# A change to a kernel

A Trainium2 kernel in Tile. Each change is traced through the code before it is run; then its result is given, and at the end why.

## The inputs

From the reference program:

~~~python
D_MODEL = 1024
BATCH = 1
SEQ = 1024
DEPTH = 2
GRID_W = 64
CTX_LEN = 256
N_MIXERS = 2
HEAD_DIM = 64
NORM_EPS = 1e-6
ATTN_SCALE = HEAD_DIM ** -0.5
A_HEADS = 16
A_KV_HEADS = 4
A_GROUP = A_HEADS // A_KV_HEADS
A_WIDTH = A_HEADS * HEAD_DIM
A_KV_WIDTH = A_KV_HEADS * HEAD_DIM
A_IN = 2 * A_WIDTH + 2 * A_KV_WIDTH
ROPE_THETA = 10000.0
ROPE_AXIS_DIM = HEAD_DIM // 2
ROPE_HALF = ROPE_AXIS_DIM // 2
Q_BLOCK = 128
B_HEADS = 16
B_WIDTH = B_HEADS * HEAD_DIM
B_IN = 4 * B_WIDTH
WIN_R = 8
WIN_C = 16
N_A_LAYERS = (DEPTH + N_MIXERS - 1) // N_MIXERS
N_B_LAYERS = DEPTH // N_MIXERS
kernel_name = "hybrid_gqa_natten_prefix_dit"
_drawn_inputs = setup_inputs
def setup_inputs(seed: int = 0) -> dict:
    key = jax.random.key(seed)
    ks = jax.random.split(key, 20)
    f32 = jnp.float32
    d = D_MODEL
    nrm = lambda k, shp, s: (jax.random.normal(k, shp, f32) * s)
    return {
        "x": nrm(ks[0], (BATCH, SEQ, d), 1.0),
        "c": nrm(ks[1], (BATCH, d), 1.0),
        "ctx": nrm(ks[2], (BATCH, CTX_LEN, d), 1.0),
        "c_ctx": nrm(ks[3], (d,), 1.0),
        "norm_g": 1.0 + nrm(ks[4], (DEPTH, d), 0.02),
        "w_mod": nrm(ks[5], (DEPTH, d, 3 * d), 0.5 * d ** -0.5),
        "b_mod": nrm(ks[6], (DEPTH, 3 * d), 0.01),
        "a_w_in": nrm(ks[7], (N_A_LAYERS, d, A_IN), d ** -0.5),
        "a_q_norm_g": 1.0 + nrm(ks[8], (N_A_LAYERS, HEAD_DIM), 0.02),
        "a_k_norm_g": 1.0 + nrm(ks[9], (N_A_LAYERS, HEAD_DIM), 0.02),
        "a_w_out": nrm(ks[10], (N_A_LAYERS, A_WIDTH, d), A_WIDTH ** -0.5),
        "b_w_in": nrm(ks[11], (N_B_LAYERS, d, B_IN), d ** -0.5),
        "b_rpb": nrm(ks[12], (N_B_LAYERS, B_HEADS, 2 * WIN_R - 1, 2 * WIN_C - 1), 0.02),
        "b_w_out": nrm(ks[13], (N_B_LAYERS, B_WIDTH, d), B_WIDTH ** -0.5),
        "final_norm_g": 1.0 + nrm(ks[14], (d,), 0.02),
    }
def setup_inputs(seed=0):
    import zlib
    import numpy as np
    out = dict(_drawn_inputs(seed))
    spreads = {}
    factors = {'ctx': 3.171,
     'norm_g': 8.0,
     'b_mod': 8.0,
     'a_q_norm_g': 8.0,
     'a_k_norm_g': 8.0,
     'b_rpb': 59.029,
     'final_norm_g': 8.337}
    for name, (base, spread) in spreads.items():
        noise = np.random.default_rng([zlib.crc32(name.encode()), seed]).standard_normal(out[name].shape)
        drawn = base * np.exp(spread * noise) if base else spread * noise
        out[name] = __import__('jax').numpy.asarray(drawn.astype(out[name].dtype))
    for name, factor in factors.items():
        out[name] = (out[name] * factor).astype(out[name].dtype)
    return out
~~~

## The kernel

This version passes the check below.

~~~python
from contextlib import ExitStack
import numpy as np
import concourse.bass as bass
import concourse.tile as tile
from concourse import mybir
from concourse.masks import make_identity
from concourse._compat import with_exitstack
F32 = mybir.dt.float32
F16 = mybir.dt.float16
BF16 = mybir.dt.bfloat16
AF = mybir.ActivationFunctionType
ALU = mybir.AluOpType
AX = mybir.AxisListType
PSUM = bass.MemoryType.PSUM
DRAM = bass.MemoryType.DRAM
P = 128
D = 1024
KT = D // P
NX = 8
NC = 2
NT = NX + NC
TOK = NT * P
HD = 64
NH = 16
NKV = 4
EPS = 1e-6
WS = 32.0
CSH = 3.0
NEG = -1.0e30
GW, GR = 64, 16
def timeline(items):
    live = [[g, float(a), (float(b) - a) / tot, 0.0] for g, a, b, tot in items]
    while live:
        it = min(live, key=lambda e: e[1] + e[2] * e[3])
        try:
            c = next(it[0])
            it[3] += c
            yield c
        except StopIteration:
            live.remove(it)
def once(f):
    f()
    yield 1.0
def run_all(g):
    for _ in g:
        pass
@with_exitstack
def trunk_kernel(ctx, tc, x, cx, cc, norm_g, b_cols, sel_c, w_mod, b_mod, a_w_in, a_qg, a_kg, a_w_out,
                 b_w_in, rpb, rpbf, b_w_out, fin_g, cos_t, sin_t, mask_q, mask_k, out):
    nc = tc.nc
    V, S, G, T, DM = nc.vector, nc.scalar, nc.gpsimd, nc.tensor, nc.sync
    main = ctx.enter_context(tc.tile_pool(name="main", bufs=1))
    com = ctx.enter_context(tc.tile_pool(name="com", bufs=2))
    dram = ctx.enter_context(tc.tile_pool(name="dram", bufs=1, space=DRAM))
    psum = ctx.enter_context(tc.tile_pool(name="psum", bufs=2, space=PSUM))
    def ps_pj(name, dt=F32, shape=(P, 512)):
        return psum.tile(list(shape), dt, name=name, tag="pj", bufs=2)
    def ps_mx(name, dt=F32, shape=(P, 512)):
        return psum.tile(list(shape), dt, name=name, tag="mx", bufs=2)
    def ps_st(name):
        return psum.tile([P, 512], F32, name=name, tag="st", bufs=2)
    def ps_pv(name):
        return psum.tile([P, 2, 129], F32, name=name, tag="pv", bufs=2)
    start_order = ExitStack()
    start_order.enter_context(tc.manual_schedule(engines={mybir.EngineType.SP}))
    idf = main.tile([P, P], F32, name="idf")
    make_identity(nc, idf)
    id16 = main.tile([P, P], F16, name="id16")
    V.tensor_copy(id16, idf)
    mhalf = main.tile([P, 8], F32, name="mhalf")
    V.memset(mhalf, -0.5)
    cct = main.tile([P, 2 * KT], F32, name="cct")
    DM.dma_start(cct, cc)
    cth = main.tile([P, 2 * KT], F32, name="cth")
    S.activation(cth, cct, AF.Tanh, scale=0.5)
    s2 = main.tile([P, KT, 32], F32, name="s2")
    G.memset(s2, 0.0)
    V.scalar_tensor_tensor(s2[:, :, 0:2], cth.rearrange("p (a b) -> p a b", b=2), 1.0,
                           cct.rearrange("p (a b) -> p a b", b=2), op0=ALU.add, op1=ALU.mult)
    sel = main.tile([P, 2], F32, name="sel")
    DM.dma_start(sel, sel_c)
    ng = main.tile([P, 2, KT], F32, name="ng")
    DM.dma_start(ng, norm_g)
    bsc = main.tile([P, 2, 2, KT], F32, name="bsc")
    DM.dma_start(bsc, b_cols)
    gb = main.tile([P, 2, KT], F32, name="gb")
    V.scalar_tensor_tensor(gb.rearrange("p a b -> p (a b)"), bsc[:, 1].rearrange("p a b -> p (a b)"), 1.0,
                           ng.rearrange("p a b -> p (a b)"), op0=ALU.add, op1=ALU.mult)
    hg = main.tile([P, 2, KT], F32, name="hg")
    V.tensor_scalar_mul(hg, ng, 0.5)
    acol = [main.tile([P, KT, 2], F32, name=f"acol{l}") for l in range(2)]
    scol = [main.tile([P, KT, 2], F32, name=f"scol{l}") for l in range(2)]
    gate_d = dram.tile([2, 2, D], F32, name="gate_d")
    def mod_cols(l, kt, pool=None):
        if pool is not None:
            tiles = []
            for j in range(2):
                wm = pool.tile([P, 4, 2, P], F32, name=f"wm{l}{kt}{j}", tag="wm", bufs=7)
                for r in range(2):
                    a = w_mod[l, 4 * j * P:4 * j * P + P, r * D + kt * P:r * D + kt * P + 1]
                    DM.dma_start(wm[:, :, r, :], bass.AP(a.tensor, a.offset, [[3 * D, P], [P * 3 * D, 4], [1, P]]))
                tiles += [wm[:, d] for d in range(4)]
        else:
            tiles = []
            for j in range(KT // 2):
                st = com.tile([P, 2, 2, P], F32, name=f"wm{l}{kt}{j}", tag="stage", bufs=4)
                for r in range(2):
                    a = w_mod[l, 2 * j * P:2 * j * P + P, r * D + kt * P:r * D + kt * P + 1]
                    DM.dma_start(st[:, :, r, :], bass.AP(a.tensor, a.offset, [[3 * D, P], [P * 3 * D, 2], [1, P]]))
                tiles += [st[:, 0], st[:, 1]]
        ps = ps_mx(f"pm{l}{kt}", shape=(P, 2, P))
        for d in range(KT):
            T.matmul(ps[32 * (d % 4):32 * (d % 4) + 32], s2[:, d, :], tiles[d], start=d < 4, stop=d >= 4)
        row = ap.tile([P, 2, P], F32, name=f"mrow{l}{kt}", tag="mrow", bufs=1)
        V.tensor_copy(row, ps)
        pc = ps_mx(f"pmc{l}{kt}", shape=(P, 2, 2))
        for r in range(2):
            T.matmul(pc[:, r, :], row[:, r, :], sel, start=True, stop=True)
        V.tensor_scalar(acol[l][:, kt, :], pc[:, 1, :], hg[:, l, kt:kt + 1], gb[:, l, kt:kt + 1], op0=ALU.mult,
                        op1=ALU.add)
        V.tensor_scalar(scol[l][:, kt, :], pc[:, 0, :], 0.5, bsc[:, 0, l, kt:kt + 1], op0=ALU.mult, op1=ALU.add)
    def mod_gates(l):
        ps = ps_mx(f"pmg{l}")
        for step in range(KT // 2):
            for j in range(4):
                kt, n = 2 * step + j // 2, j % 2
                st = com.tile([P, 512], F32, name=f"wg{l}{step}{j}", tag="stage", bufs=4)
                DM.dma_start(st, w_mod[l, kt * P:(kt + 1) * P, 2 * D + n * 512:2 * D + n * 512 + 512])
                T.matmul(ps[32 * j:32 * j + 2, :], s2[:, kt, 0:2], st, start=step == 0, stop=step == KT // 2 - 1)
            yield 910
        for j in range(2):
            row = ap.tile([2, 512], F32, name=f"row{l}{j}", tag="row", bufs=2)
            DM.dma_start(row, b_mod[l:l + 1, 2 * D + j * 512:2 * D + j * 512 + 512].broadcast_to([2, 512]))
            for i in range(2):
                V.scalar_tensor_tensor(row, ps[64 * i + 32 * j:64 * i + 32 * j + 2, :], 0.5, row, op0=ALU.mult,
                                       op1=ALU.add)
            V.tensor_scalar_mul(row, row, 1.0 / WS)
            DM.dma_start(gate_d[l, :, j * 512:j * 512 + 512], row)
        yield 100
    def rstd_from(pool, ss, n, mul, add, tag):
        ms = pool.tile([P, 8], F32, name="ms_" + tag, tag="ms" + tag, bufs=2)
        V.tensor_scalar(ms[:, 0:n], ss, mul, add, op0=ALU.mult, op1=ALU.add)
        rs = pool.tile([P, 8], F32, name="rs_" + tag, tag="rs" + tag, bufs=2)
        G.tensor_tensor(rs[:, 0:n], ms[:, 0:n], mhalf[:, 0:n], op=ALU.pow)
        return rs
    def ln_tile(pool, xt, l, s, hi, lo, c0, nm):
        jk = pool.tile([P, D], BF16, name="xj" + nm, tag="xj", bufs=1)
        ss = pool.tile([P, 1], F32, name="lss" + nm, tag="lss", bufs=2)
        S.activation(jk, xt, AF.Square, accum_out=ss)
        rs = rstd_from(pool, ss, 1, 1.0 / D, EPS, "ln")
        V.tensor_scalar_mul(xt, xt, rs[:, 0:1])
        for hf in range(2):
            ps = ps_pj(f"pl{nm}{hf}", shape=(P, 4, P))
            for j in range(4):
                kt = hf * 4 + j
                T.transpose(ps[:, j, :], xt[:, kt * P:(kt + 1) * P], idf)
            tf = pool.tile([P, 4, P], F32, name=f"tf{nm}{hf}", tag="tf", bufs=2)
            for j in range(4):
                kt = hf * 4 + j
                S.activation(tf[:, j, :], ps[:, j, :], AF.Identity, scale=acol[l][:, kt, s:s + 1],
                             bias=scol[l][:, kt, s:s + 1])
            k4 = slice(hf * 4, hf * 4 + 4)
            V.tensor_copy(hi[:, k4, c0:c0 + P], tf)
            V.tensor_tensor(lo[:, k4, c0:c0 + P], tf, hi[:, k4, c0:c0 + P], op=ALU.subtract)
            yield 450
    def load_w(wt, src_ap, kt0, nk, width, nm):
        st = com.tile([P, 512], F32, name="ws" + nm, tag="stage", bufs=4)
        ins = src_ap(st)
        h = wt[:, 0, kt0:kt0 + nk, :].rearrange("p a b -> p (a b)")
        o = wt[:, 1, kt0:kt0 + nk, :].rearrange("p a b -> p (a b)")
        S.activation(h, st, AF.Copy, scale=WS)
        V.scalar_tensor_tensor(o, st, WS, h, op0=ALU.mult, op1=ALU.subtract)
        return ins
    def proj24(ps_out, lhs, rhs):
        n = 0
        for kt in range(KT):
            for a, b in ((0, 0), (0, 1), (1, 0)):
                T.matmul(ps_out, lhs(a, kt), rhs(b, kt), start=n == 0, stop=n == 3 * KT - 1)
                n += 1
    x_hi = main.tile([P, KT, NX * P], F16, name="x_hi", tag="X0")
    x_lo = main.tile([P, KT, NX * P], F16, name="x_lo", tag="X1")
    xstage = [main.tile([P, 4, D], F32, name=f"xstage{j}", tag=f"Y{j}") for j in range(2)]
    tc.swap_default_side()
    ypool = ExitStack()
    yp = ypool.enter_context(tc.tile_pool(name="yp", bufs=1))
    oc_hi = yp.tile([P, KT, NC * P], F16, name="oc_hi")
    oc_lo = yp.tile([P, KT, NC * P], F16, name="oc_lo")
    tc.swap_default_side()
    apool = ExitStack()
    ap = apool.enter_context(tc.tile_pool(name="apool", bufs=1))
    xc_hi = ap.tile([P, KT, NC * P], F16, name="xc_hi")
    xc_lo = ap.tile([P, KT, NC * P], F16, name="xc_lo")
    k1 = ap.tile([P, NKV, TOK], F16, name="k1")
    k2 = ap.tile([P, NKV, TOK], F16, name="k2")
    v1 = ap.tile([P, NT, NKV, 129], F16, name="v1")
    G.memset(k2[64:65], 1.0)
    G.memset(v1[:, :, :, 64:65], 2.0 * WS * WS)
    gcq = ap.tile([P, NX, HD], F32, name="gcq")
    gsq = ap.tile([P, NX, HD], F32, name="gsq")
    gcol = ap.tile([P, HD], F32, name="gq")
    gks = ap.tile([P, HD], F32, name="gk")
    def hA(part, kt, t):
        if t < NX:
            return (x_hi, x_lo)[part][:, kt, t * P:(t + 1) * P]
        return (xc_hi, xc_lo)[part][:, kt, (t - NX) * P:(t - NX + 1) * P]
    def norm_rope_split(pool, psv, nt, nh, t0, gc, gs, gplain, nm):
        n = nt * nh
        qn = pool.tile([P, 4, HD], F32, name="qn" + nm, tag="qb", bufs=2)
        S.copy(qn, psv)
        sq = pool.tile([P, 4, HD], F32, name="sq" + nm, tag="qa", bufs=2)
        G.tensor_tensor(sq, qn, qn, op=ALU.mult)
        ss = pool.tile([P, 4], F32, name="qss" + nm, tag="qss", bufs=2)
        V.tensor_reduce(ss, sq, axis=AX.X, op=ALU.add)
        rs = rstd_from(pool, ss, n, 1.0 / HD, EPS * WS * WS, "q")
        V.tensor_tensor(qn, qn, rs[:, 0:n].unsqueeze(2).broadcast_to([P, n, HD]), op=ALU.mult)
        t1 = pool.tile([P, 4, HD], F32, name="t1" + nm, tag="qa", bufs=2)
        q16 = pool.tile([P, 4, 2, HD], F16, name="q16" + nm, tag="q16", bufs=2)
        if t0 < NX:
            t2 = pool.tile([P, 4, HD], F32, name="t2" + nm, tag="qc", bufs=2)
            gcb = gc[:, t0:t0 + nt].unsqueeze(2).broadcast_to([P, nt, nh, HD])
            V.tensor_tensor(t1.rearrange("p (t h) d -> p t h d", t=nt), qn.rearrange("p (t h) d -> p t h d", t=nt),
                            gcb, op=ALU.mult)
            gsb = gs[:, t0:t0 + nt].unsqueeze(2).broadcast_to([P, nt, nh, HD])
            G.tensor_tensor(t2.rearrange("p (t h) d -> p t h d", t=nt), qn.rearrange("p (t h) d -> p t h d", t=nt),
                            gsb, op=ALU.mult)
            t1v = t1.rearrange("p n (g a k) -> p (n g) a k", a=2, k=16)
            t2v = t2.rearrange("p n (g a k) -> p (n g) a k", a=2, k=16)[:, :, ::-1, :]
            V.tensor_tensor(t1v, t1v, t2v, op=ALU.add)
        else:
            V.tensor_tensor(t1, qn, gplain.unsqueeze(1).broadcast_to([P, n, HD]), op=ALU.mult)
        S.copy(q16[:, :, 0, :], t1)
        V.tensor_tensor(q16[:, :, 1, :], t1, q16[:, :, 0, :], op=ALU.subtract)
        return q16
    lpool = ExitStack()
    lp = lpool.enter_context(tc.tile_pool(name="lpool", bufs=1))
    gck = lp.tile([P, NX, HD], F32, name="gck")
    gsk = lp.tile([P, NX, HD], F32, name="gsk")
    wkv = lp.tile([P, 2, KT, 512], F16, name="wkv")
    def a_src(kt0, nk, ncol):
        starts = ncol
        wd = 512 // (nk * len(starts))
        step = starts[1] - starts[0] if len(starts) > 1 else wd
        def f(st):
            for j in range(nk):
                a = a_w_in[(kt0 + j) * P:(kt0 + j + 1) * P, starts[0]:starts[0] + 1]
                src = bass.AP(a.tensor, a.offset, [[2560, P], [step, len(starts)], [1, wd]])
                ins = DM.dma_start(st[:, j * (512 // nk):(j + 1) * (512 // nk)].rearrange("p (r c) -> p r c", c=wd),
                                   src)
            return ins
        return f
    ct = lp.tile([P, NX, HD], F32, name="ct")
    sn = lp.tile([P, NX, HD], F32, name="sn")
    def load_tables():
        DM.dma_start(ct, cos_t)
        DM.dma_start(sn, sin_t)
        DM.dma_start(gcol, a_qg[0:1, :].broadcast_to([P, HD]))
        DM.dma_start(gks, a_kg[0:1, :].broadcast_to([P, HD]))
        V.tensor_scalar_mul(gcol, gcol, HD ** -0.5)
        for g, c_, s_ in ((gks, gck, gsk), (gcol, gcq, gsq)):
            gv = g.unsqueeze(1).broadcast_to([P, NX, HD])
            G.tensor_tensor(c_, ct, gv, op=ALU.mult)
            G.tensor_tensor(s_, sn, gv, op=ALU.mult)
    xts = {}
    def ln_pre(t):
        xt = xstage[t // 4][:, t % 4] if t < NX else lp.tile([P, D], F32, name=f"xt{t}", tag="xt", bufs=2)
        DM.dma_start(xt, x[t * P:(t + 1) * P, :] if t < NX else cx[(t - NX) * P:(t - NX + 1) * P, :])
        jk = lp.tile([P, D], BF16, name=f"xj{t}", tag="xj", bufs=1)
        ss = lp.tile([P, 1], F32, name=f"xss{t}", tag="lss", bufs=2)
        S.activation(jk, xt, AF.Square, accum_out=ss)
        rs = rstd_from(lp, ss, 1, 1.0 / D, EPS, "ln")
        V.tensor_scalar_mul(xt, xt, rs[:, 0:1])
        xts[t] = xt
    def h_kt(t0, n, kt):
        s, hi, lo, c0 = (0, x_hi, x_lo, t0 * P) if t0 < NX else (1, xc_hi, xc_lo, 0)
        ps = ps_pj(f"pl{t0}{kt}", shape=(P, n, P))
        for j in range(n):
            T.transpose(ps[:, j, :], xts[t0 + j][:, kt * P:(kt + 1) * P], idf)
        tf = lp.tile([P, 4, P], F32, name=f"tf{t0}{kt}", tag="tf", bufs=2)
        S.activation(tf[:, 0:n], ps, AF.Identity, scale=acol[0][:, kt, s:s + 1], bias=scol[0][:, kt, s:s + 1])
        c = slice(c0, c0 + n * P)
        tv = tf[:, 0:n].rearrange("p a b -> p (a b)")
        V.tensor_copy(hi[:, kt, c], tv)
        V.tensor_tensor(lo[:, kt, c], tv, hi[:, kt, c], op=ALU.subtract)
    def kv_mm(ps, t, kt):
        for n, (a, b) in enumerate(((0, 0), (0, 1), (1, 0))):
            T.matmul(ps, hA(a, kt, t), wkv[:, b, kt, :], start=kt == 0 and n == 0, stop=kt == KT - 1 and n == 2)
    def kv_post(ps, t):
        vv = ps[:, 256:512].rearrange("p (h d) -> p h d", d=HD)
        S.copy(v1[:, t, :, 0:HD], vv)
        V.tensor_tensor(v1[:, t, :, 65:129], vv, v1[:, t, :, 0:HD], op=ALU.subtract)
        k16 = norm_rope_split(lp, ps[:, 0:256].rearrange("p (h d) -> p h d", d=HD), 1, NKV, t, gck, gsk, gks,
                              f"k{t}")
        pt = ps_mx(f"pkt{t}", dt=F16, shape=(P, 4, P))
        for g in range(NKV):
            T.transpose(pt[:, g, :], k16[:, g].rearrange("p a d -> p (a d)"), id16)
        c = slice(t * P, (t + 1) * P)
        S.copy(k1[0:64, :, c], pt[0:64])
        V.tensor_copy(k2[0:64, :, c], pt[64:128])
        V.tensor_copy(k1[64:128, :, c], k1[0:64, :, c])
    def ps_kv(t):
        tag = "st" if t % 4 < 2 else "pv"
        return psum.tile([P, 512], F32, name=f"pkv{t}", tag=tag, bufs=2)
    for t in range(4):
        ln_pre(t)
    mod_cols(0, 0, lp)
    banks = {t: ps_kv(t) for t in range(4)}
    for kt in range(KT):
        load_w(wkv, a_src(kt, 1, [1024, 1280]), kt, 1, 512, f"kv{kt}")
        if kt + 1 < KT:
            mod_cols(0, kt + 1, lp)
        if kt >= 4:
            ln_pre(kt)
        if kt == 6:
            load_tables()
        h_kt(0, 4, kt)
        for t in range(4):
            kv_mm(banks[t], t, kt)
    for t in range(8, 10):
        ln_pre(t)
    start_order.close()
    for kt in range(KT):
        h_kt(4, 4, kt)
        if kt % 2:
            kv_post(banks[kt // 2], kt // 2)
    for t in range(4, NT):
        banks[t] = ps_kv(t)
        for kt in range(KT):
            kv_mm(banks[t], t, kt)
        if t < NX:
            for kt in (2 * t - 8, 2 * t - 7):
                h_kt(8, 2, kt)
        kv_post(banks[t], t)
    lpool.close()
    o_hi = main.tile([P, KT, NX * P], F16, name="oa_hi", tag="Y0")
    o_lo = main.tile([P, KT, NX * P], F16, name="oa_lo", tag="Y1")
    apool2 = ExitStack()
    aq = apool2.enter_context(tc.tile_pool(name="aq", bufs=2))
    apool3 = ExitStack()
    aj = apool3.enter_context(tc.tile_pool(name="aj", bufs=2))
    NPAIR = NH // 2
    PT0, PTN = (0, 4, 8), (4, 4, 2)
    pairs = {}
    wa = {}
    hold = {}
    def a_load(u):
        wa[u] = aj.tile([P, 2, KT, 256], F16, name=f"wa{u}", tag="wa", bufs=2)
        for j in range(KT // 2):
            ins = load_w(wa[u], a_src(2 * j, 2, [u * P, 1536 + u * P]), 2 * j, 2, 256, f"a{u}{j}")
            if u == 3:
                hold["dma"] = ins.ins
            yield 1.0
    def a_proj(u, at):
        q16s = {}
        def mm(b):
            wt = wa[u]
            pt_ = b // 2
            if b % 2 == 0:
                n = PTN[pt_]
                pairs[(u, pt_)] = tuple(
                    aq.tile([P, 2, n * P], F16, name=f"{w}{u}{pt_}", tag=f"{w}{pt_}", bufs=2) for w in ("q1", "q2")
                ) + (aq.tile([P, n, P], F32, name=f"sz{u}{pt_}", tag=f"sz{pt_}", bufs=2),
                     [aq.tile([P, 4, 3], F32, name=f"mxp{u}{pt_}{i}", tag=f"mxp{i}", bufs=3) for i in range(2)])
            sz = pairs[(u, pt_)][2]
            ps = ps_pj(f"pa{u}{b}", shape=(P, 2, 2, P))
            for i in range(2):
                t = 2 * b + i
                n = 0
                for kt in range(KT):
                    for a, w in ((0, 0), (0, 1), (1, 0)):
                        T.matmul(ps[:, :, i, :], hA(a, kt, t), wt[:, w, kt, :], start=n == 0, stop=n == 3 * KT - 1)
                        n += 1
                        if n % 3 == 0:
                            yield 320
            q16s[b] = norm_rope_split(aj, ps[:, 0].rearrange("p t (h d) -> p (t h) d", d=HD), 2, 2, 2 * b, gcq, gsq,
                                      gcol, f"q{u}{b}")
            th = aj.tile([P, 2 * P], F32, name=f"th{u}{b}", tag="th", bufs=2)
            zf = ps[:, 1].rearrange("p t f -> p (t f)")
            S.activation(th, zf, AF.Tanh, scale=0.5 / WS)
            o = 2 * (b % 2)
            V.scalar_tensor_tensor(sz[:, o:o + 2].rearrange("p t f -> p (t f)"), th, 1.0, zf, op0=ALU.add,
                                   op1=ALU.mult)
        def post(b):
            q1, q2 = pairs[(u, b // 2)][0:2]
            pt = ps_mx(f"pqt{u}{b}", dt=F16, shape=(P, 4, P))
            for j in range(4):
                T.transpose(pt[:, j, :], q16s[b][:, j].rearrange("p a d -> p (a d)"), id16)
            c = slice((b % 2) * 256, (b % 2) * 256 + 256)
            S.copy(q1[:, :, c].rearrange("p h (t q) -> p h t q", q=P), pt.rearrange("p (t h) q -> p h t q", h=2))
            V.tensor_copy(q2[0:64, :, c], q1[0:64, :, c])
            yield 220
        def mgen(b):
            q1, _, _, mxs = pairs[(u, b // 2)]
            g = u // 2
            for i in range(2):
                if b < NX // 2:
                    for t in (2 * (b % 2), 2 * (b % 2) + 1):
                        for ch in range(2):
                            pm = ps_mx(f"pm{u}{b}{i}{t}{ch}")
                            T.matmul(pm, q1[0:64, i, t * P:(t + 1) * P], k1[0:64, g, ch * 512:(ch + 1) * 512],
                                     start=True, stop=True)
                            V.tensor_reduce(mxs[i][:, t, ch:ch + 1], pm, axis=AX.X, op=ALU.max)
                            yield 220
                pm = ps_mx(f"pmc{u}{b}{i}", shape=(P, 2, 256))
                t0 = 2 * (b % 2)
                for j in range(2):
                    T.matmul(pm[:, j, :], q1[0:64, i, (t0 + j) * P:(t0 + j + 1) * P], k1[0:64, g, NX * P:TOK],
                             start=True, stop=True)
                V.tensor_reduce(mxs[i][:, t0:t0 + 2, 2], pm, axis=AX.X, op=ALU.max)
                yield 220
        def rows(pt_):
            q2, mxs = pairs[(u, pt_)][1], pairs[(u, pt_)][3]
            n = PTN[pt_]
            for i in range(2):
                if pt_ < 2:
                    mx = aq.tile([P, 4], F32, name=f"mx{u}{pt_}{i}", tag="mxa", bufs=2)
                    V.tensor_reduce(mx, mxs[i], axis=AX.X, op=ALU.max)
                else:
                    mx = mxs[i][:, :, 2]
                nm16 = aq.tile([P, 4], F16, name=f"nm{u}{pt_}{i}", tag="nm", bufs=2)
                V.tensor_scalar(nm16[:, 0:n], mx[:, 0:n], -1.0, CSH, op0=ALU.mult, op1=ALU.add)
                put_rows(nm16, q2, i, n, f"{u}{pt_}{i}")
                yield 200
        items = []
        for b in range(NT // 2):
            v = at + 0.2 * b
            items.append((mm(b), v, v + 0.2, 5120))
            items.append((post(b), v + 0.29, v + 0.30, 220))
            m = 2200 if b < 4 else 440
            items.append((mgen(b), v + 0.31, v + 0.31 + 0.2 * m / 2200, m))
            if b in (1, 3, 4):
                v += 0.52 if b < 4 else 0.36
                items.append((rows(b // 2), v, v + 0.02, 400))
        return items
    def put_rows(nm16, q2, i, ntile, nm):
        for c0 in range(0, ntile, 4):
            n = min(4, ntile - c0)
            pr = ps_mx(f"pr{nm}{c0}")
            for j in range(n):
                T.matmul(pr[64:65, j * P:(j + 1) * P], nm16[:, c0 + j:c0 + j + 1], id16, start=True, stop=True)
            S.copy(q2[64:65, i, c0 * P:(c0 + n) * P], pr[64:65, 0:n * P])
    def o_evict(pool, pv, og, ot, sz, t0, i, nm):
        oc = pool.tile([P, 2, HD], F32, name="oc" + nm, tag="oc", bufs=2)
        S.copy(oc, pv[:, :, 65:129])
        rs = pool.tile([P, 2], F32, name="ors" + nm, tag="ors", bufs=2)
        V.reciprocal(rs, pv[:, :, 64])
        V.tensor_tensor(oc, pv[:, :, 0:HD], oc, op=ALU.add)
        for t in range(2):
            V.scalar_tensor_tensor(og[:, ot + t, i * HD:(i + 1) * HD], oc[:, t], rs[:, t:t + 1],
                                   sz[:, t0 + t, i * HD:(i + 1) * HD], op0=ALU.mult, op1=ALU.mult)
    nsplit = [0]
    def p_split(hi, lo, p32, every=7):
        nsplit[0] += 1
        eng = V if nsplit[0] % every == 0 else G
        eng.tensor_tensor(lo, p32, hi, op=ALU.subtract)
    def pv_mm(pvs, hi, lo, rhs_hl, rhs_h, n, first, last):
        for t in range(n):
            o = pvs[t // 2]
            T.matmul(o[:, t % 2, :], hi[:, t * P:(t + 1) * P], rhs_hl, start=first and t % 2 == 0, stop=False)
            T.matmul(o[:, t % 2, 0:65], lo[:, t * P:(t + 1) * P], rhs_h, start=False, stop=last and t % 2 == 1)
    def o_out(og, n, hi, lo, u, c0, nm):
        po = psum.tile([P, 4, P], F32, name="po" + nm, tag="pv", bufs=2)
        for t in range(n):
            T.transpose(po[:, t, :], og[:, t, :], idf)
        c = slice(c0, c0 + n * P)
        pf = po[:, 0:n].rearrange("p t q -> p (t q)")
        S.copy(hi[:, u, c], pf)
        V.tensor_tensor(lo[:, u, c], pf, hi[:, u, c], op=ALU.subtract)
    og_t = {}
    def a_att(u, pt_):
        q1, q2, sz, _ = pairs[(u, pt_)]
        g = u // 2
        n = PTN[pt_]
        pend = []
        def flush(lag):
            while len(pend) > lag:
                pend.pop(0)()
        def p_tiles(st, nm):
            ph = aq.tile([P, 512], F16, name="ph" + nm, tag="ph", bufs=5)
            S.activation(ph, st, AF.Exp)
            p32 = aq.tile([P, 512], F32, name="pf" + nm, tag="pf", bufs=3)
            S.activation(p32, st, AF.Exp)
            pl = aq.tile([P, 512], F16, name="pl" + nm, tag="pl", bufs=5)
            p_split(ph, pl, p32, 7 if u < 7 else 2)
            return ph, pl
        og = aq.tile([P, 4, P], F32, name=f"og{u}{pt_}", tag="og", bufs=2)
        for i in range(2):
            pvs = [ps_pv(f"pv{u}{i}{pt_}{j}") for j in range(n // 2)]
            if pt_ < 2:
                for kt in range(NT):
                    st = ps_st(f"st{u}{i}{pt_}{kt}")
                    kc = slice(kt * P, (kt + 1) * P)
                    T.matmul(st, k1[:, g, kc], q1[:, i, :], start=True, stop=False)
                    T.matmul(st, k2[0:65, g, kc], q2[0:65, i, :], start=False, stop=True)
                    ph, pl = p_tiles(st, f"{u}{i}{pt_}{kt}")
                    pend.append(lambda pvs=pvs, ph=ph, pl=pl, kt=kt: pv_mm(
                        pvs, ph, pl, v1[:, kt, g, :], v1[:, kt, g, 0:65], 4, kt == 0, kt == NT - 1))
                    flush(3)
                    yield 800
            else:
                st = ps_st(f"stc{u}{i}")
                for j in range(2):
                    kc = slice((NX + j) * P, (NX + j + 1) * P)
                    o = st[:, j * 256:(j + 1) * 256]
                    T.matmul(o, k1[:, g, kc], q1[:, i, :], start=True, stop=False)
                    T.matmul(o, k2[0:65, g, kc], q2[0:65, i, :], start=False, stop=True)
                ph, pl = p_tiles(st, f"c{u}{i}")
                def cpv(pvs=pvs, ph=ph, pl=pl):
                    for j in range(2):
                        c = slice(j * 256, (j + 1) * 256)
                        pv_mm(pvs, ph[:, c], pl[:, c], v1[:, NX + j, g, :], v1[:, NX + j, g, 0:65], 2, j == 0, j == 1)
                pend.append(cpv)
                yield 800
            def fin(pvs=pvs, i=i):
                for j, pv in enumerate(pvs):
                    o_evict(aq, pv, og, 2 * j, sz, 2 * j, i, f"{u}{i}{pt_}{j}")
                if i == 1:
                    if pt_ < 2:
                        o_out(og, 4, o_hi, o_lo, u, pt_ * 512, f"{u}{pt_}")
                    else:
                        o_out(og, 2, oc_hi, oc_lo, u, 0, f"{u}c")
            pend.append(fin)
        flush(0)
        yield 800
    wout = {}
    def load_wout(src, nm):
        ws = []
        wout[nm] = ws
        for hf in range(2):
            w = main.tile([P, 2, KT, 512], F16, name=f"wo{nm}{hf}", tag=f"X{hf}")
            ws.append(w)
            for kt in range(KT):
                def f(st, kt=kt, hf=hf):
                    DM.dma_start(st, src[kt * P:(kt + 1) * P, hf * 512:(hf + 1) * 512])
                load_w(w, f, kt, 1, 512, f"o{nm}{kt}{hf}")
                yield 100
    run_all(a_load(0))
    PSH = 0.47
    first = 0.75
    items = a_proj(0, -first)
    items.append((a_load(1), -0.5, -0.2, 4))
    for u in range(NPAIR):
        for pt_, v, c in ((0, u, 16800), (1, u + PSH, 16800), (2, u + 2 * PSH, 2400)):
            items.append((a_att(u, pt_), v, v + (PSH if pt_ < 2 else 1 - 2 * PSH), c))
        if u + 1 < NPAIR:
            items += a_proj(u + 1, u + 1 - first)
        if u + 2 < NPAIR:
            items.append((a_load(u + 2), u + 0.5, u + 0.95, 4))
    items.append((mod_gates(0), 0.1, 0.4, 3740))
    items.append((mod_gates(1), 1.1, 1.4, 3740))
    for kt in range(KT):
        v = 2.1 + 0.5 * kt + (0.0 if kt % 2 == 0 else -0.1)
        items.append((once(lambda kt=kt: mod_cols(1, kt)), v, v + 0.01, 1))
    opool = ExitStack()
    x1_d = dram.tile([NX * P, D], F32, name="x1_d")
    gts, x1s, ops = {}, {}, {}
    def open_out():
        apool3.close()
        tc.swap_default_side()
        ops["op"] = opool.enter_context(tc.tile_pool(name="opool", bufs=1))
        tc.swap_default_side()
    def a_out(t, halves=(0, 1), tag="st"):
        op = ops["op"]
        s = 0 if t < NX else 1
        if s not in gts:
            gts[s] = op.tile([P, D], F32, name=f"gt{s}", tag="gt", bufs=1)
            DM.dma_start(gts[s], gate_d[0, s:s + 1, :].broadcast_to([P, D]))
        if t not in x1s:
            xt = op.tile([P, D], F32, name=f"xr{t}", tag="xt", bufs=1 if t < 4 else 1)
            DM.dma_start(xt, x[t * P:(t + 1) * P, :] if t < NX else cx[(t - NX) * P:(t - NX + 1) * P, :])
            x1s[t] = (op.tile([P, D], F32, name=f"x1{t}", tag="x1", bufs=4), xt)
        x1, xt = x1s[t]
        oh, ol = (o_hi, o_lo) if t < NX else (oc_hi, oc_lo)
        c = slice(t * P, (t + 1) * P) if t < NX else slice((t - NX) * P, (t - NX + 1) * P)
        for hf in halves:
            ps = psum.tile([P, 512], F32, name=f"poa{t}{hf}", tag=tag, bufs=2)
            hc = slice(hf * 512, (hf + 1) * 512)
            w = wout["a"][hf]
            n = 0
            for kt in range(KT):
                for a, b in ((0, 0), (0, 1), (1, 0)):
                    T.matmul(ps, (oh, ol)[a][:, kt, c], w[:, b, kt, :], start=n == 0, stop=n == 3 * KT - 1)
                    n += 1
                yield 640
            V.tensor_tensor(x1[:, hc], ps, gts[s][:, hc], op=ALU.mult)
            G.tensor_tensor(x1[:, hc], x1[:, hc], xt[:, hc], op=ALU.add)
        if t < NX and halves[-1] == 1:
            DM.dma_start(x1_d[t * P:(t + 1) * P, :], x1)
    items.append((load_wout(a_w_out, "a"), 7.3, 7.47, 1600))
    items.append((once(open_out), 7.471, 7.48, 1))
    for t in range(4):
        items.append((a_out(t, tag="pj"), 7.5 + 0.25 * t, 7.75 + 0.25 * t, 10240))
    run_all(timeline(items))
    apool2.close()
    apool.close()
    bpool = ctx.enter_context(tc.tile_pool(name="bpool", bufs=1))
    hb_hi = bpool.tile([P, KT, TOK], F16, name="hb_hi")
    hb_lo = bpool.tile([P, KT, TOK], F16, name="hb_lo")
    tc.swap_default_side()
    lnpool = ExitStack()
    lnp = lnpool.enter_context(tc.tile_pool(name="lnpool", bufs=1))
    tc.swap_default_side()
    def b_ln(t):
        yield from ln_tile(lnp, x1s[t][0], 1, 0 if t < NX else 1, hb_hi, hb_lo, t * P, f"b{t}")
    for step in ("l0", "l1", "o4", "l2", "l3", "o5", "l4", "o6", "l5", "o7", "l6", "o80", "o90", "l7", "o81", "l8",
                 "o91", "l9"):
        t = int(step[1])
        if step[0] == "l":
            run_all(b_ln(t))
        elif len(step) == 2:
            run_all(a_out(t))
        else:
            run_all(a_out(t, (int(step[2]),), "st" if t == 8 else "pv"))
    lnpool.close()
    opool.close()
    ypool.close()
    bl = ctx.enter_context(tc.tile_pool(name="bl", bufs=1))
    tc.swap_default_side()
    bq = ctx.enter_context(tc.tile_pool(name="bq", bufs=2))
    mq = bl.tile([P, 5, P], BF16, name="mq")
    mk = bl.tile([P, 5, P], BF16, name="mk")
    DM.dma_start(mq, mask_q)
    DM.dma_start(mk, mask_k)
    ob_hi = main.tile([P, KT, NX * P], F16, name="ob_hi", tag="Y0")
    ob_lo = main.tile([P, KT, NX * P], F16, name="ob_lo", tag="Y1")
    toe = []
    for nm, src in (("q", rpb), ("k", rpbf)):
        td = dram.tile([GR, NH, 31, GR], F32, name="toe" + nm)
        with tc.issue_after(hold["dma"]):
            for r in range(GR):
                a = bass.AP(src.tensor, src.offset + 15 - r, [[31 * 31, NH], [31, 31], [1, GR]])
                DM.dma_start(td[r], a)
        toe.append(td)
    bpairs = {}
    tabs = {}
    hb = (hb_hi, hb_lo)
    def b_table(h, w):
        td, mk_, nm = ((toe[0], mq, "q"), (toe[1], mk, "k"))[w]
        tb = bl.tile([P, 5, P], F32, name=f"tb{nm}{h}", tag="tb" + nm, bufs=2)
        tabs[(h, w)] = tb
        flat = tb[:, 1:4].rearrange("p a b -> p (a b)")
        for c in range(8):
            DM.dma_start(flat[c * GR:(c + 1) * GR, :],
                         td[:, h].rearrange("r e k -> r (e k)")[:, (7 - c) * GR:(7 - c) * GR + 384])
        G.tensor_tensor(tb[:, 0], tb[:, 1], mk_[:, 0], op=ALU.add)
        G.tensor_tensor(tb[:, 4], tb[:, 3], mk_[:, 4], op=ALU.add)
        G.tensor_tensor(tb[:, 1:4], tb[:, 1:4], mk_[:, 1:4], op=ALU.add)
    wb = {}
    def b_load(u):
        wb[u] = main.tile([P, 2, KT, 512], F16, name=f"wb{u}", tag=f"X{u % 2}")
        for kt in range(KT):
            def src(st, kt=kt):
                a = b_w_in[kt * P:(kt + 1) * P, u * P:u * P + 1]
                DM.dma_start(st.rearrange("p (r c) -> p r c", c=P),
                             bass.AP(a.tensor, a.offset, [[4 * D, P], [D, 4], [1, P]]))
            load_w(wb[u], src, kt, 1, 512, f"b{u}{kt}")
            yield 1.0
    def b_qk(u):
        wt = wb[u]
        q1 = bq.tile([P, 2, NX * P], F16, name=f"bq1{u}", tag="q1")
        q2 = bq.tile([P, 2, NX * P], F16, name=f"bq2{u}", tag="q2")
        k1_ = bq.tile([P, 2, TOK], F16, name=f"bk1{u}", tag="k1")
        k2_ = bq.tile([P, 2, TOK], F16, name=f"bk2{u}", tag="k2")
        v1_ = bq.tile([P, NT, 2, 129], F16, name=f"bv1{u}", tag="v1")
        sz = bq.tile([P, NX, P], F32, name=f"bsz{u}", tag="sz")
        bpairs[u] = (q1, q2, k1_, k2_, v1_, sz)
        G.memset(k2_[64:65], 1.0)
        G.memset(v1_[:, :, :, 64:65], 2.0 * WS * WS)
        for which in range(2):
            for c0, n in ((0, 512), (512, 512)) + (((1024, 256),) if which else ()):
                ps = ps_pj(f"pb{u}{which}{c0}")
                m = 0
                for kt in range(KT):
                    for a, b in ((0, 0), (0, 1), (1, 0)):
                        T.matmul(ps[:, 0:n], wt[:, a, kt, which * P:(which + 1) * P], hb[b][:, kt, c0:c0 + n],
                                 start=m == 0, stop=m == 3 * KT - 1)
                        m += 1
                        if m % 3 == 0:
                            yield 640 * n / 512
                for i in range(2):
                    src = ps[i * 64:(i + 1) * 64, 0:n]
                    cs = slice(c0, c0 + n)
                    if which == 0:
                        sc = HD ** -0.5 / WS
                        S.activation(q1[0:64, i, cs], src, AF.Copy, scale=sc)
                        V.scalar_tensor_tensor(q1[64:128, i, cs], src, sc, q1[0:64, i, cs], op0=ALU.mult,
                                               op1=ALU.subtract)
                        V.tensor_copy(q2[0:64, i, cs], q1[0:64, i, cs])
                    else:
                        S.activation(k1_[0:64, i, cs], src, AF.Copy, scale=1.0 / WS)
                        V.scalar_tensor_tensor(k2_[0:64, i, cs], src, 1.0 / WS, k1_[0:64, i, cs], op0=ALU.mult,
                                               op1=ALU.subtract)
                        V.tensor_copy(k1_[64:128, i, cs], k1_[0:64, i, cs])
    def b_vz(u):
        wt = wb[u]
        v1_, sz = bpairs[u][4:6]
        for b in range(NT // 2):
            ps = ps_pj(f"pvz{u}{b}", shape=(P, 2, 2, P))
            for j in range(2):
                t = 2 * b + j
                m = 0
                for kt in range(KT):
                    for a, w in ((0, 0), (0, 1), (1, 0)):
                        if b < NX // 2:
                            T.matmul(ps[:, :, j, :], hb[a][:, kt, t * P:(t + 1) * P], wt[:, w, kt, 256:512],
                                     start=m == 0, stop=m == 3 * KT - 1)
                        else:
                            T.matmul(ps[:, 0, j, :], hb[a][:, kt, t * P:(t + 1) * P], wt[:, w, kt, 256:384],
                                     start=m == 0, stop=m == 3 * KT - 1)
                        m += 1
                        if m % 3 == 0:
                            yield 320
            for j in range(2):
                vv = ps[:, 0, j].rearrange("p (h d) -> p h d", d=HD)
                S.copy(v1_[:, 2 * b + j, :, 0:HD], vv)
                V.tensor_tensor(v1_[:, 2 * b + j, :, 65:129], vv, v1_[:, 2 * b + j, :, 0:HD], op=ALU.subtract)
            if b < NX // 2:
                th = bq.tile([P, 2 * P], F32, name=f"bth{u}{b}", tag="th", bufs=1)
                zf = ps[:, 1].rearrange("p t f -> p (t f)")
                S.activation(th, zf, AF.Tanh, scale=0.5 / WS)
                V.scalar_tensor_tensor(sz[:, 2 * b:2 * b + 2].rearrange("p t f -> p (t f)"), th, 1.0, zf,
                                       op0=ALU.add, op1=ALU.mult)
    def b_max(u, i):
        q1, q2, k1_, k2_, v1_, sz = bpairs[u]
        tq = tabs[(2 * u + i, 0)]
        mn = bl.tile([P, NX], F32, name=f"bmn{u}{i}", tag="bmn", bufs=2)
        mc = bl.tile([P, NX], F32, name=f"bmc{u}{i}", tag="bmc", bufs=2)
        for t in range(NX):
            lo_, hi_ = max(0, t - 1), min(NX, t + 2)
            n = hi_ - lo_
            pm = ps_mx(f"bpm{u}{i}{t}", shape=(P, 4, P))
            T.matmul(pm[:, 0:n].rearrange("p a b -> p (a b)"), q1[0:64, i, t * P:(t + 1) * P],
                     k1_[0:64, i, lo_ * P:hi_ * P], start=True, stop=True)
            tsel = tq[:, 2:5:2] if t == 0 else (tq[:, 0:3:2] if t == NX - 1 else tq[:, 1:4])
            jk = bl.tile([P, 3, P], BF16, name=f"jk{u}{i}{t}", tag="jk", bufs=1)
            V.tensor_tensor_reduce(jk[:, 0:n], pm[:, 0:n], tsel, op0=ALU.add, op1=ALU.max, scale=1.0,
                                   scalar=-3.0e38, accum_out=mn[:, t:t + 1])
            yield 170
            if t % 2:
                pm = ps_mx(f"bpc{u}{i}{t}", shape=(P, 2, 256))
                for j in range(2):
                    T.matmul(pm[:, j, :], q1[0:64, i, (t - 1 + j) * P:(t + j) * P], k1_[0:64, i, NX * P:TOK],
                             start=True, stop=True)
                V.tensor_reduce(mc[:, t - 1:t + 1], pm, axis=AX.X, op=ALU.max)
                yield 220
        V.tensor_tensor(mn, mn, mc, op=ALU.max)
        nm16 = bl.tile([P, NX], F16, name=f"bnm{u}{i}", tag="bnm", bufs=2)
        V.tensor_scalar(nm16, mn, -1.0, CSH, op0=ALU.mult, op1=ALU.add)
        put_rows(nm16, q2, i, NX, f"b{u}{i}")
        yield 300
    def b_att(u, i):
        q1, q2, k1_, k2_, v1_, sz = bpairs[u]
        tk = tabs[(2 * u + i, 1)]
        pend = []
        def flush(lag):
            while len(pend) > lag:
                pend.pop(0)()
        def s_block(kt, qc, n, nm):
            st = ps_st(nm)
            kc = slice(kt * P, (kt + 1) * P)
            T.matmul(st[:, 0:n], k1_[:, i, kc], q1[:, i, qc], start=True, stop=False)
            T.matmul(st[:, 0:n], k2_[0:65, i, kc], q2[0:65, i, qc], start=False, stop=True)
            return st
        pn = {}
        for hf in range(2):
            pvs = [ps_pv(f"bpv{u}{i}{hf}{j}") for j in range(2)]
            if i == 0:
                og_t[hf] = bl.tile([P, 4, P], F32, name=f"bog{u}{hf}", tag=f"og{hf}", bufs=1)
            og = og_t[hf]
            for j in range(2):
                st = s_block(NX + j, slice(hf * 512, (hf + 1) * 512), 512, f"bsc{u}{i}{hf}{j}")
                nm = f"{u}{i}{hf}{j}"
                ch = bl.tile([P, 512], F16, name="bch" + nm, tag="ch", bufs=2)
                S.activation(ch, st, AF.Exp)
                cf = bl.tile([P, 512], F32, name="bcf" + nm, tag="cf", bufs=2)
                S.activation(cf, st, AF.Exp)
                cl = bl.tile([P, 512], F16, name="bcl" + nm, tag="cl", bufs=2)
                p_split(ch, cl, cf)
                pend.append(lambda pvs=pvs, ch=ch, cl=cl, j=j: pv_mm(
                    pvs, ch, cl, v1_[:, NX + j, i, :], v1_[:, NX + j, i, 0:65], 4, j == 0, False))
                flush(2)
                yield 850
            for kt in (range(0, 5) if hf == 0 else range(5, 8)):
                lo_, hi_ = max(0, kt - 1), min(NX, kt + 2)
                m = hi_ - lo_
                n = m * P
                st = s_block(kt, slice(lo_ * P, hi_ * P), n, f"bsn{u}{i}{kt}")
                nm = f"{u}{i}{kt}"
                pb = bl.tile([P, 3, P], F32, name="bpn" + nm, tag="pn", bufs=2)
                sv = st[:, 0:n].rearrange("p (a b) -> p a b", b=P)
                if kt == 0:
                    V.tensor_tensor(pb[:, 0:2], sv, tk[:, 2:4], op=ALU.add)
                elif kt == 1:
                    V.tensor_tensor(pb[:, 0:3:2], sv[:, 0:3:2], tk[:, 0:4:3], op=ALU.add)
                    V.tensor_tensor(pb[:, 1], sv[:, 1], tk[:, 2], op=ALU.add)
                elif kt == 6:
                    V.tensor_tensor(pb[:, 0:3:2], sv[:, 0:3:2], tk[:, 1:5:3], op=ALU.add)
                    V.tensor_tensor(pb[:, 1], sv[:, 1], tk[:, 2], op=ALU.add)
                elif kt == 7:
                    V.tensor_tensor(pb[:, 0:2], sv, tk[:, 1:3], op=ALU.add)
                else:
                    V.tensor_tensor(pb, sv, tk[:, 1:4], op=ALU.add)
                ph = bl.tile([P, 3, P], F16, name="bph" + nm, tag="pnh", bufs=5)
                S.activation(ph[:, 0:m], pb[:, 0:m], AF.Exp)
                S.activation(pb[:, 0:m], pb[:, 0:m], AF.Exp)
                pl = bl.tile([P, 3, P], F16, name="bpl" + nm, tag="pnl", bufs=5)
                p_split(ph[:, 0:m], pl[:, 0:m], pb[:, 0:m])
                pn[kt] = (ph, pl, lo_)
                yield 320
            def fin(pvs=pvs, og=og, hf=hf):
                for j in range(2):
                    t0 = hf * 4 + 2 * j
                    todo = [(kt, t) for kt in range(NX) for t in range(2) if abs(kt - (t0 + t)) <= 1]
                    for x_, (kt, t) in enumerate(todo):
                        ph, pl, l_ = pn[kt]
                        b_ = t0 + t - l_
                        T.matmul(pvs[j][:, t, :], ph[:, b_, :], v1_[:, kt, i, :], start=False, stop=False)
                        T.matmul(pvs[j][:, t, 0:65], pl[:, b_, :], v1_[:, kt, i, 0:65], start=False,
                                 stop=x_ == len(todo) - 1)
                    o_evict(bl, pvs[j], og, 2 * j, sz, t0, i, f"b{u}{i}{hf}{j}")
                if i == 1:
                    o_out(og, 4, ob_hi, ob_lo, u, hf * 512, f"b{u}{hf}")
            pend.append(fin)
        flush(0)
        yield 2000
    C_QK, C_VZ, C_BM = 40 * 640 - 8 * 320, 8 * 10 * 320 * 3 // 3, 8 * 170 + 4 * 220 + 300
    def b_proj(u):
        return timeline([(b_qk(u), 0, 0.47, 23040), (b_vz(u), 0.47, 1, 25600),
                         (b_max(u, 0), 0.53, 0.76, C_BM), (b_max(u, 1), 0.76, 0.99, C_BM)])
    C_BP = 23040 + 25600 + 2 * C_BM
    C_BA = 4 * 850 + 8 * 320 + 2000
    for h in range(2):
        b_table(h, 0)
    run_all(b_load(0))
    run_all(timeline([(b_proj(0), 0, 1, C_BP), (b_load(1), 0.2, 0.6, 8),
                      (once(lambda: b_table(0, 1)), 0.8, 0.9, 1), (once(lambda: b_table(1, 1)), 0.85, 0.9, 1)]))
    items = []
    for u in range(NPAIR):
        items.append((b_att(u, 0), u, u + 0.5, C_BA))
        items.append((b_att(u, 1), u + 0.5, u + 1, C_BA))
        if u + 1 < NPAIR:
            items.append((b_proj(u + 1), u - (0.08 if u else 0), u + 0.92, C_BP))
            for i in range(2):
                h = 2 * (u + 1) + i
                items.append((once(lambda h=h: b_table(h, 0)), u + 0.05 + 0.03 * i, u + 1, 1))
                items.append((once(lambda h=h: b_table(h, 1)), u + (0.55, 1.01)[i], u + 2, 1))
        if u + 2 < NPAIR:
            items.append((b_load(u + 2), u + 0.02, u + 0.45, 8))
    items.append((load_wout(b_w_out, "b"), 7.0, 7.5, 800))
    run_all(timeline(items))
    fp = bl
    g1 = bq.tile([P, D], F32, name="g1", tag="sz")
    DM.dma_start(g1, gate_d[1, 0:1, :].broadcast_to([P, D]))
    fg = bq.tile([P, D], F32, name="fg", tag="sz")
    DM.dma_start(fg, fin_g.broadcast_to([P, D]))
    for t in range(NX):
        xt = bq.tile([P, D], F32, name=f"xf{t}", tag="k1")
        DM.dma_start(xt, x1_d[t * P:(t + 1) * P, :])
        x2 = bq.tile([P, D], F32, name=f"x2{t}", tag="k2")
        c = slice(t * P, (t + 1) * P)
        for hf in range(2):
            ps = ps_st(f"pob{t}{hf}")
            hc = slice(hf * 512, (hf + 1) * 512)
            proj24(ps, lambda a, kt: (ob_hi, ob_lo)[a][:, kt, c], lambda b, kt: wout["b"][hf][:, b, kt, :])
            V.tensor_tensor(x2[:, hc], ps, g1[:, hc], op=ALU.mult)
            G.tensor_tensor(x2[:, hc], x2[:, hc], xt[:, hc], op=ALU.add)
        ot = bq.tile([P, D], F32, name=f"ot{t}", tag="v1")
        ss = fp.tile([P, 1], F32, name=f"fss{t}", tag="fss", bufs=2)
        S.activation(ot, x2, AF.Square, accum_out=ss)
        rs = rstd_from(fp, ss, 1, 1.0 / D, EPS, "fin")
        V.scalar_tensor_tensor(ot, x2, rs[:, 0:1], fg, op0=ALU.mult, op1=ALU.mult)
        DM.dma_start(out[t * P:(t + 1) * P, :], ot)
def _tables():
    idx = np.arange(GW * GR)
    col, row = idx // GR, idx % GR
    inv = (np.float32(10000.0) ** (-np.arange(0, 32, 2, dtype=np.float32) / np.float32(32))).astype(np.float32)
    ang = np.stack([row.astype(np.float32)[:, None] * inv, col.astype(np.float32)[:, None] * inv], 1)
    cos, sin = np.cos(ang), np.sin(ang)
    c64 = np.stack([cos, cos], 2).reshape(-1, HD)
    s64 = np.stack([sin, -sin], 2).reshape(-1, HD)
    lay = lambda a: np.ascontiguousarray(a.reshape(NX, P, HD).transpose(1, 0, 2)).astype(np.float32)
    p = np.arange(P)
    c_, r_ = p // GR, p % GR
    r0 = np.clip(r_ - 4, 0, 8)
    rowok = (r_[None, :] >= r0[:, None]) & (r_[None, :] < r0[:, None] + 8)
    lt = c_[None, :] < c_[:, None]
    q = np.zeros((P, 5, P), bool)
    q[:, 0] = rowok
    q[:, 1] = rowok & ~lt
    q[:, 2] = rowok
    q[:, 3] = rowok & lt
    q[:, 4] = rowok
    k = np.zeros((P, 5, P), bool)
    k[:, 0] = rowok.T
    k[:, 1] = (rowok & lt).T
    k[:, 2] = rowok.T
    k[:, 3] = (rowok & ~lt).T
    k[:, 4] = rowok.T
    import ml_dtypes
    m = lambda b: np.where(b, 0.0, NEG).astype(ml_dtypes.bfloat16)
    return lay(c64), lay(s64), m(q), m(k)
def kernel(**inputs):
    import concourse.bacc as _bacc
    import concourse.tile as _tile
    from concourse import mybir as _mybir
    from concourse.bass_utils import run_bass_kernel_spmd as _run
    i = {k: np.asarray(v) for k, v in inputs.items()}
    cos_t, sin_t, mask_q, mask_k = _tables()
    rp = np.pad(i["b_rpb"][0].transpose(0, 2, 1), ((0, 0), (0, 0), (8, 8)))
    arrs = {
        "x": i["x"][0].reshape(GR, GW, D).transpose(1, 0, 2).reshape(GR * GW, D),
        "cx": i["ctx"][0],
        "cc": np.stack([i["c"][0], i["c_ctx"]], -1).reshape(KT, P, 2).transpose(1, 0, 2).reshape(P, 2 * KT),
        "norm_g": i["norm_g"].reshape(2, KT, P).transpose(2, 0, 1),
        "b_cols": i["b_mod"][:, 0:2 * D].reshape(2, 2, KT, P).transpose(3, 1, 0, 2),
        "sel_c": (np.arange(P)[:, None] % 32 == np.arange(2)[None, :]).astype(np.float32),
        "w_mod": i["w_mod"],
        "b_mod": i["b_mod"],
        "a_w_in": i["a_w_in"][0],
        "a_qg": i["a_q_norm_g"],
        "a_kg": i["a_k_norm_g"],
        "a_w_out": i["a_w_out"][0],
        "b_w_in": i["b_w_in"][0],
        "rpb": rp,
        "rpbf": rp[:, ::-1, ::-1],
        "b_w_out": i["b_w_out"][0],
        "fin_g": i["final_norm_g"][None, :],
        "cos_t": cos_t,
        "sin_t": sin_t,
        "mask_q": mask_q,
        "mask_k": mask_k,
    }
    nc = _bacc.Bacc("TRN2", target_bir_lowering=False, num_devices=1)
    arrays, args = {}, []
    for name, a in arrs.items():
        a = np.ascontiguousarray(a)
        arrays[f"in_{name}"] = a
        args.append(nc.dram_tensor(f"in_{name}", a.shape, _mybir.dt.from_np(a.dtype), kind="ExternalInput").ap())
    args.append(nc.dram_tensor("out_0", (GR * GW, D), _mybir.dt.float32, kind="ExternalOutput").ap())
    with _tile.TileContext(nc, schedule_with_timeline_sim=True) as tc:
        trunk_kernel(tc, *args)
    r = _run(nc, [arrays], core_ids=[0])
    o = np.asarray(r.results[0]["out_0"])
    return np.ascontiguousarray(o.reshape(GW, GR, D).transpose(1, 0, 2)).reshape(1, GR * GW, D)
~~~

## The check

Each version is built for the chip and then run in the instruction-level simulator with its race detector on. The run must end, and the outputs must be finite and agree with the reference within bounds. A version can fail by a data race, a semaphore race, a deadlock, NaN or inf, wrong values, a read of memory that it has not written, or a refusal by the build. The simulator fills memory that was never written with NaN and refuses most reads of bytes that still belong to an earlier tile. Tile gives a tile its slot at its first write; tiles of one tag take their slots in the order in which the code first writes them, while other ready work may be reordered; a deadlock over slots is found when the kernel is built.

## Change 1, to the kernel above

~~~diff
--- before.py
+++ after.py
@@ -535,16 +535,19 @@
                 yield 100
     run_all(a_load(0))
     PSH = 0.47
-    first = 0.75
-    items = a_proj(0, -first)
-    items.append((a_load(1), -0.5, -0.2, 4))
+    AT = [u - (0.75, 0.75, 0.75, 0.75, 0.8, 0.9, 1.0, 1.2)[u] for u in range(NPAIR)]
+    items = []
     for u in range(NPAIR):
-        for pt_, v, c in ((0, u, 16800), (1, u + PSH, 16800), (2, u + 2 * PSH, 2400)):
-            items.append((a_att(u, pt_), v, v + (PSH if pt_ < 2 else 1 - 2 * PSH), c))
-        if u + 1 < NPAIR:
-            items += a_proj(u + 1, u + 1 - first)
-        if u + 2 < NPAIR:
-            items.append((a_load(u + 2), u + 0.5, u + 0.95, 4))
+        if u < NPAIR - 2:
+            w = ((0, u, u + PSH, 16800), (1, u + PSH, u + 2 * PSH, 16800), (2, u + 2 * PSH, u + 1, 2400))
+        else:
+            v = 0.5 * (u - NPAIR + 2)
+            w = ((0, 6 + v, 6.5 + v, 16800), (1, 7 + v, 7.47 + v, 16800), (2, 7.47 + v, 7.5 + v, 2400))
+        for pt_, v0, v1_, c in w:
+            items.append((a_att(u, pt_), v0, v1_, c))
+        items += a_proj(u, AT[u])
+        if u:
+            items.append((a_load(u), AT[u - 1] + 0.05, AT[u - 1] + 0.5, 4))
     items.append((mod_gates(0), 0.1, 0.4, 3740))
     items.append((mod_gates(1), 1.1, 1.4, 3740))
     for kt in range(KT):
@@ -585,10 +588,10 @@
             G.tensor_tensor(x1[:, hc], x1[:, hc], xt[:, hc], op=ALU.add)
         if t < NX and halves[-1] == 1:
             DM.dma_start(x1_d[t * P:(t + 1) * P, :], x1)
-    items.append((load_wout(a_w_out, "a"), 7.3, 7.47, 1600))
-    items.append((once(open_out), 7.471, 7.48, 1))
+    items.append((load_wout(a_w_out, "a"), 6.85, 7.0, 1600))
+    items.append((once(open_out), 7.01, 7.02, 1))
     for t in range(4):
-        items.append((a_out(t, tag="pj"), 7.5 + 0.25 * t, 7.75 + 0.25 * t, 10240))
+        items.append((a_out(t, tag="pj"), 7.1 + 0.25 * t, 7.35 + 0.25 * t, 10240))
     run_all(timeline(items))
     apool2.close()
     apool.close()
~~~

### Trace

1. The diff, hunk by hunk.
 - Hunk 1, `AT = [...]`: one start per pair for `a_proj`: -0.75, 0.25, 1.25, 2.25, 3.2, 4.1, 5.0, 5.8. It moves matmuls into PSUM tag `pj`, and writes to `q1`, `q2`, `sz`, `mxp`, `q16`.
 - Hunk 1, attention windows: u<6 keep their windows. For u=6, v=0: pt 0 at 6.0 to 6.5, pt 1 at 7.0 to 7.47, pt 2 at 7.47 to 7.5. For u=7, v=0.5: pt 0 at 6.5 to 7.0, pt 1 at 7.5 to 7.97, pt 2 at 7.97 to 8.0. These use PSUM tags `st`, `pv` and SBUF `ph`, `pl`, `og`.
 - Hunk 1, `a_load(u)` now at `AT[u - 1] + 0.05` to `+ 0.5`: tag `wa` (2 slots), tag `stage` (4 slots).
 - Hunk 2: `load_wout` at 6.85 to 7.0 (tags `X0`, `X1`), `open_out` at 7.01 (closes `apool3`, opens `opool`), `a_out` t=0..3 from 7.1 in steps of 0.25 (tag `pj`).
 No shape, operand or engine changes. Only the order in which `timeline` issues the pieces moves.

2. The meaning of the order. `timeline` always takes `min(live, key=lambda e: e[1] + e[2] * e[3])`, so a piece is traced at start plus its fraction done. Tile takes dependencies from that traced order: a read is ordered after writes traced before it, and a write traced later is ordered after the read. Thus a reader must be traced after its writer.

3. `load_wout` and the X slots. Question: is `x_hi` still read after 6.85? It is read by `hA` for t<8, that is `mm(0)` to `mm(3)`. For u=7, `mm(3)` runs from 5.8+0.6=6.4 to 6.6. `mm(4)` reads `xc_hi`. The last read is traced at about 6.6, so X0 and X1 are free for release. Closed.

4. `open_out` at 7.01 closes `aj`. Users of `aj`: the last `a_load(7)` runs 5.05 to 5.5; `mm(4)` of u=7 ends at 6.6+0.2=6.8 with its `norm_rope_split`; `post(4)` reads `q16s[4]` at 6.6+0.29=6.89. All are traced before 7.01. Closed by `items.append((post(b), v + 0.29, v + 0.30, 220))`.

5. `a_out` t=0..3 reads `o_hi[:, kt, 0:512]` for all kt 0..7, so it needs `o_out` of pt 0 for every u. For u=7 the generator yields 20 times 800 =16000, then `flush(0)` traces `fin` at 6.5 + 0.5*16000/16800 = 6.976. `wout["a"]` has both halves by 7.0. The first `a_out` is at 7.1. Closed for order.

6. `wa` slots. `wa[u]` takes the slot of `wa[u-2]`, whose last read is at AT[u-2]+1.0. For u=2: 0.30 against 0.25. For u=5: 3.25 against 3.25. For u=6: 4.15 against 4.2. For u=7: 5.05 against 5.1. So for u=6 the first write of `wa[6]` is traced while `mm(4)` of u=4 still has matmuls to come. Is that a cycle? The remaining matmuls of `mm(4)` write a PSUM tile already begun and read `wa[4]` and `xc_hi`; they need no `stage` slot and nothing from `wa[6]`. The write of `wa[6]` waits for their end, while other ready work may pass it. No cycle is visible.

7. `pj` and `q16` under overlapping projections. From 5.8 to 6.0 `mm(4)` of u=6 and `mm(0)` of u=7 run together: two `pj` tiles, two slots, and `mm(3)` of u=6 ended at 5.8. `q16`: the tiles of (6,3), (6,4), (7,0) come in turn; (6,3) is read by `post(3)` at 5.6+0.29=5.89, before (7,0) is written at 6.0. (7,1) at 6.2 needs (6,4), read at 6.09. Closed.

8. `q1`, `q2`, `sz`, two slots per pt. The tiles of u=7 take those of u=5. `att(5,0)` ends at 5.47 and the first `post(0)` of u=7 is at 6.09; pt 1 and pt 2 of u=5 end at 5.94 and 6.0, before their successors. `mxp` has three slots per i; `rows` of u=6 reads (6,0) at 5.72, and `mgen(0)` of u=7 writes from 6.11. Closed.

9. Attention against its producers, for the moved windows. `a_att` reads `q2[0:65, i, :]` in `T.matmul(st, k2[0:65, g, kc], q2[0:65, i, :], start=False, stop=True)`. Rows 0 to 63 come from `post`; row 64 comes only from `S.copy(q2[64:65, i, c0 * P:(c0 + n) * P], pr[64:65, 0:n * P])` in `put_rows`, called by `rows`.
 - Before the change: `rows` of pt 0 is at u-0.75+0.2+0.52 = u-0.03, before `att` at u.
 - u=4: 3.2+0.72=3.92, before 4. u=5: 4.1+0.72=4.82, before 5. u=6: 5.0+0.72=5.72, before 6.0.
 - u=7: `v = at + 0.2 * b` gives 5.8+0.2=6.0 for b=1, and `v += 0.52` gives 6.52. `att(7,0)` starts at 6.5.
 Is row 64 written by then? At key 6.5 `timeline` takes `a_att(7, 0)`, since `rows` has key 6.52. The first trip, i=0 and kt=0, traces both score matmuls, so row 64 of `q2` is read, all 512 columns. The second trip has key 6.5+0.5*800/16800 = 6.524. Only at 6.52 does `rows` trace the copy for i=0, and at 6.53 for i=1.
 So the kt=0 read has no writer traced before it. The later copy to row 64 depends on that read as a write after a read, so it cannot repair it.

10. The contents of row 64 at that moment. The `q2` tile for (7,0) got its slot at `V.tensor_copy(q2[0:64, :, c], q1[0:64, :, c])`, which leaves partition 64 alone. No memset of `q2` exists; `G.memset(k2[64:65], 1.0)` is on the key side only. The slot last held `q2` of u=5 pt 0, so those bytes are that earlier tile's row. The simulator refuses such a read.

11. Neighbouring reads. `q1` rows for pt 0 of u=7 come from `post(0)` at 6.09 and `post(1)` at 6.29, both before 6.5. `sz` of pt 0 is complete at 6.2. For pt 1 of u=7, `rows` is at 6.4+0.52=6.92, before 7.5; for pt 2 it is at 6.6+0.36=6.96, before 7.97. For u=6 pt 1, 5.0+0.6+0.52=6.12, before 7.0. Only the first block of (7,0) is early.

12. Weighing. The X slots, the pool closing and the `wa` overlap close. The read of `q2[64:65, 0, :]` by the first score matmul of pair 7, part 0, happens before its only writer is traced, on every schedule, because the key 6.5 is below 6.52. The forecast is a read of memory that the tile never wrote and that still holds another tile's row. Wrong scores would follow if the run went on, but the read comes first.

Verdict before the run: it reads memory that it has not written, or goes out of bounds (chance of passing: 4 in 100).

### Result

The version read memory that it had not written, or went out of bounds.

~~~text
RuntimeError: Attempt to read data for sbuf tensor q270_10393 (id: 1669) accessed memory that's potentially conflicting with
  - q250_7720 (line 360, id: 1249)
~~~

## Trying a fix

Step 9 found this fault: q270_10393 is `q2` of pair 7, part 0. Step 10 found q250_7720, pair 5's tile, whose row still fills the slot. Part 0 must start after 6.53, when `rows` traces its second copy; moving only its window leaves the projections alone.

~~~diff
--- before.py
+++ after.py
@@ -543,5 +543,5 @@
         else:
             v = 0.5 * (u - NPAIR + 2)
-            w = ((0, 6 + v, 6.5 + v, 16800), (1, 7 + v, 7.47 + v, 16800), (2, 7.47 + v, 7.5 + v, 2400))
+            w = ((0, 6.05 + v, 6.5 + v, 16800), (1, 7 + v, 7.47 + v, 16800), (2, 7.47 + v, 7.5 + v, 2400))
         for pt_, v0, v1_, c in w:
             items.append((a_att(u, pt_), v0, v1_, c))
~~~

Pair 7, part 0 now starts at 6.55, after both row copies at 6.52 and 6.53. Its flush comes at 6.55 + 0.45*16000/16800 = 6.979, before part 1 of pair 6 at 7.0 and `a_out` at 7.1. Pair 6 starts at 6.05, long after its rows at 5.72, and flushes by 6.479. No tile or slot is added. The remaining risk is a second fault behind the first, chiefly in the overlapping `wa` slots or the earlier `opool`. Chance of passing: 88 in 100.

The patched version passed the check.

The run confirms the new order on the simulator, not on a chip. The patch cures the fault; it gives up 0.05 of both early windows. "moving only its window" is false: `6.05 + v` also moves pair 6's. "must start after 6.53" is false too: the i=0 copy at 6.52 binds, since i=1 is first read ten trips, more than 0.2, after the start. An `AT[7]` below 5.78 would also put the i=0 copy before the key 6.5.

## Why change 1 failed

The rule is this: Tile orders a read only after writes traced earlier, and `timeline` traces the smaller key first. Before the change, `rows` of part 0 stood 0.03 ahead of its attention for every pair. A chip would likely be harmed too (not run): the kt=0 block would add pair 5's negated maximum where the other blocks of i=0 add pair 7's.

The trace in hindsight. The forecast was right, and step 9 decided it: with the next trip at about 6.524, only the kt=0 block of i=0 is early. Step 10 named the old tile, which the message confirms.

Two false steps. Step 1 says that no engine changes, but `nsplit` counts calls in traced order: pair 6's part 1 now starts at call 293 instead of 273, so `nsplit[0] % every == 0` gives V its second, ninth and sixteenth splits instead of its first, eighth and fifteenth; the patched version has the same order, so this is not the fault. Step 12 says the row is read "by the first score matmul"; that one reads `k1` and `q1`, and the second reads `q2[0:65, i, :]`, as step 9 has it.

Step 6 closed on "No cycle is visible", without a closing line, and drew its overlap for u=6 alone, though its own numbers show one for u=7 too. The patched version keeps both (4.15 against 4.2, 5.05 against 5.1) and passes, which settles that doubt there.

To carry over. When a change moves issue keys of interleaved generators, compute for each reader the key of every writer of every partition it reads, including a single row written late by a separate piece, and check that the writer's key is smaller than that of the trip that reads. On a tie, `min` takes the piece that stands earlier in the list.
